# A change to a kernel

A Trainium2 kernel in raw Bass. Each change is traced through the code before it is run; then its result is given, and at the end why.

## The inputs

From the reference program:

~~~python
D_MODEL = 1024
BATCH = 1
SEQ = 256
DEPTH = 1
HEAD_DIM = 64
BLOCK_Q = 128
N_SB_HEADS = 4
DIL_PATTERNS = ((128, 1), (512, 4), (2048, 16))
N_DIL_GROUPS = len(DIL_PATTERNS)
N_DIL_HEADS = 4
N_FOX_HEADS = 4
N_DIFF_HEADS = 4
DIFF_QK_DIM = HEAD_DIM // 2
N_BRANCH = 4
BRANCH_WIDTH = 4 * HEAD_DIM
D_FF = 4 * D_MODEL
RMS_EPS = 1e-6
N_ALIBI = N_DIL_GROUPS * N_DIL_HEADS + N_DIFF_HEADS
SB_W = N_SB_HEADS * HEAD_DIM
DIL_W = N_DIL_GROUPS * N_DIL_HEADS * HEAD_DIM
FOX_W = N_FOX_HEADS * HEAD_DIM
DIFF_QK_W = N_DIFF_HEADS * 2 * DIFF_QK_DIM
DIFF_V_W = N_DIFF_HEADS * HEAD_DIM
GATE_W = N_BRANCH * D_MODEL
SPLIT_SIZES = (SB_W,) * 3 + (DIL_W,) * 3 + (FOX_W,) * 3 + (N_FOX_HEADS,) + (DIFF_QK_W, DIFF_QK_W, DIFF_V_W) + (GATE_W,)
D_IN = sum(SPLIT_SIZES)
SPLIT_OFFSETS = tuple(sum(SPLIT_SIZES[:i + 1]) for i in range(len(SPLIT_SIZES) - 1))
D_MIX = D_MODEL
ATTN_WIDTH = D_MIX // 2
CONV_WIDTH = D_MIX - ATTN_WIDTH
N_HEADS = 8
CONV_KERNEL = 31
MOBA_BLOCK = 256
def setup_inputs(seed=0):
    out = dict(first_inputs(seed))
    for name, value in second_inputs(seed + 1).items():
        if name != "x":
            out[name + "_2"] = value
    return out
def setup_inputs(seed=0):
    import zlib
    import numpy as np
    out = dict(_drawn_inputs(seed))
    spreads = {}
    factors = {'lambda_k1': 2.991,
     'lambda_q2': 5.798,
     'lambda_k2': 5.549,
     'norm1_g_2': 5.032,
     'glu_b_2': 5.659,
     'q_norm_g_2': 8.0,
     'k_norm_g_2': 8.0,
     'dw_b_2': 10.284,
     'conv_ln_g_2': 18.052,
     'conv_ln_b_2': 20.333,
     'norm2_g_2': 3.906}
    for name, (base, spread) in spreads.items():
        noise = np.random.default_rng([zlib.crc32(name.encode()), seed]).standard_normal(out[name].shape)
        drawn = base * np.exp(spread * noise) if base else spread * noise
        out[name] = __import__('jax').numpy.asarray(drawn.astype(out[name].dtype))
    for name, factor in factors.items():
        out[name] = (out[name] * factor).astype(out[name].dtype)
    return out
~~~

## The kernel

This version passes the check below. Parts that the changes do not touch are left out, as marked.

~~~python
import concourse.bass as bass
from concourse import mybir
from contextlib import ExitStack
F32 = mybir.dt.float32
F32R = mybir.dt.float32r
ALU = mybir.AluOpType
ACT = mybir.ActivationFunctionType
AX = mybir.AxisListType
D = 1024
S = 256
EPS = 1e-6
DFF1 = 4096
DFF2 = 2816
NRAW = 4
NSPL = 4
NPC = 4
NEG = -1e30
SLOPES = [2.0 ** (-8.0 * i / 16) for i in range(1, 17)]
SL_DIL = [SLOPES[0:4], SLOPES[8:12], SLOPES[12:16]]
SL_DIFF = SLOPES[4:8]
PAR = {}
CST = {}
def _layout():
# ... lines 24 to 30 stand in the diff
    n = 0
    for name, w in (("ident", 128), ("g_mix", 8), ("maskF", 256)):
        CST[name] = (n, w)
        n += w
    CST["_n0"] = n
    n = 0
    for name, w in (("DD", 1536), ("MB", 384), ("UO", 256), ("LG", 128)):
        CST[name] = (n, w)
        n += w
    CST["_n1"] = n
_layout()
CH1 = [(0, 512), (512, 512), (1024, 512), (1536, 512), (2048, 512), (2560, 512), (3072, 512),
       (3584, 260), (3844, 512), (4356, 256)] + [(4612 + 512 * i, 512) for i in range(8)]
PAIRS = {0: [(0, "qk", 0, 0.125), (256, "qk", 2, 1.0)],
         1: [(0, "v", 0, None), (256, "qk", 4, 0.125)],
         2: [(0, "qk", 6, 0.125), (256, "qk", 8, 0.125)],
         3: [(0, "qk", 12, 1.0), (256, "qk", 14, 1.0)],
         4: [(0, "qk", 10, 1.0), (256, "v", 256, None)],
         5: [(0, "v", 512, None), (256, "v", 768, None)],
         6: [(0, "qk", 16, 0.125), (256, "qk", 18, 1.0)],
         7: [(0, "v", 1024, None)],
         8: [(0, "qk", 20, 32 ** -0.5), (256, "qk", 22, 1.0)],
         9: [(0, "v", 1280, None)]}
CLS = (2, 3, 5)
QP = [(c, col, dst, sc) for c in range(10) for col, kind, dst, sc in PAIRS[c] if kind == "qk"]
VP = {6: (13, 14, 15, 16), 8: (17, 18, 19, 20), 10: (21, 22, 22, 23), 16: (29, 30, 31, 32),
      18: (33, 34, 35, 36), 20: (41, 42, 43, 44), 22: (45, 46, 47, 48)}
CH2 = [(2048, 512), (1536, 512), (0, 512), (512, 512), (1024, 512)]
HC2 = [4, 4, 4, 4, 4, 2]
W_ACC = {(0, 0): 3, (1, 0): 4, (0, 1): 7, (1, 1): 0}
# ... lines 61 to 135 left out
    def wait_ge(self, sem, v):
        if v > self.had.get(sem.num, 0):
            self.e.wait_ge(sem, v)
            self.had[sem.num] = v
# ... lines 140 to 142 left out
def build(nc, ctx, x_d, xt_d, w_in, w_br, w_out, w_up, w_dn, w_in2, w_out2, w_g2, w_u2, w_gu, w_d2, par_d, par2_d, cst_d, tw_d, out_d):
    def sb(name, shape, dt=F32, c=ctx):
        return c.enter_context(nc.sbuf_tensor(name, shape, dt))
# ... lines 146 to 159 left out
    with ExitStack() as r1:
        qk2T = sb("qk2T", [128, 12, S], c=r1)
    with ExitStack() as r2:
        Bhi = sb("Bhi", [128, 8, S], F32R, c=r2)
        Blo = sb("Blo", [128, 8, S], F32R, c=r2)
        gap = ExitStack()
        with ExitStack() as r5:
            LGr = sb("LGr", [128, 128], F32R, c=r5)
        gates = sb("gates", [128, 2, 4096], c=gap)
        r1 = ExitStack()
        qkB = sb("qkB", [128, 8, S], c=r1)
        V = sb("V", [128, 2, 1536], c=r1)
        Sb = sb("Sb", [128, 2, 768], c=r1)
        with ExitStack() as r5:
            LH = sb("LH", [128, 2, 768], F32R, c=r5)
        PT = sb("PT", [128, 2, 768], c=r1)
        cs1 = sb("cs1", [128, N1], c=r1)
        nlf = sb("nlf", [128, 2, 128], c=r1)
        r1.close()
        r3 = ExitStack()
        r4 = ExitStack()
        hhi = sb("hhi", [128, 2, 4, S], F32R, c=r4)
        hlo = sb("hlo", [128, 2, 4, S], F32R, c=r4)
        hT = sb("hT", [128, 2, 4, S], c=r4)
        r4.close()
        tw = sb("tw", [128, 3, 2048], c=r3)
        ust = sb("ust", [128, 2, 2, 512], c=r3)
        V2 = sb("V2", [128, 2, 512], c=r3)
        tg = sb("tg", [128, 2, 512], c=r3)
        rope = sb("rope", [128, 2, 256], c=r3)
# ... lines 190 to 196 stand in the diff
        PT2 = sb("PT2", [128, 2, 512], c=g2)
        S2 = sb("S2", [128, 3, 384], c=g2)
        odd = sb("odd", [128, 2, 144], c=g2)
        g2.close()
    b = [ctx.enter_context(nc.psum_tensor(f"b{i}", [128, 512], F32)) for i in range(3)]
    SS = ctx.enter_context(nc.psum_tensor("SS", [128, 1024], F32))
    TT = ctx.enter_context(nc.psum_tensor("TT", [128, 1024], F32))
    OO = ctx.enter_context(nc.psum_tensor("OO", [128, 512], F32))
    bank = {0: b[0][:], 1: b[1][:], 2: b[2][:], 3: SS[:, 0:512], 4: SS[:, 512:1024],
            5: TT[:, 0:512], 6: TT[:, 512:1024], 7: OO[:]}
    def sem(name):
        return ctx.enter_context(nc.semaphore(name))
    d_raw = [sem(f"d_raw{i}") for i in range(NRAW)]
    d_piece = [sem(f"d_piece{i}") for i in range(4 * NPC)]
    d_xt = [sem(f"d_xt{i}") for i in range(5)]
    d_cs0, d_gain = sem("d_cs0"), sem("d_gain")
    d_x0, d_x1, d_par, d_cst, d_cs1, d_par2, d_tw, d_tw3, d_hp, d_out = [
        sem(n) for n in ("d_x0", "d_x1", "d_par", "d_cst", "d_cs1", "d_par2", "d_tw", "d_tw3", "d_hp",
                         "d_out")]
    s_mm, s_xt, s_tp = sem("s_mm"), sem("s_xt"), sem("s_tp")
    s_sz, s_sc, s_spv = sem("s_sb_scores"), sem("s_sb_sums"), sem("s_sb_pv")
    s_z, s_t, s_o, s_fc = sem("s_scores"), sem("s_pturn"), sem("s_pv"), sem("s_fsum")
    s_ut, s_rt, s_cp = sem("s_uturn"), sem("s_rturn"), sem("s_convpe")
    s_az, s_at, s_ap, s_l1, s_l2 = sem("s_a_scores"), sem("s_a_turn"), sem("s_a_pv"), sem("s_ln1"), sem("s_ln2")
    s_hi, s_xh, s_ev, s_sq = sem("s_whi"), sem("s_xhi"), sem("s_evac"), sem("s_squares")
    s_lx, s_tpa, s_sl, s_sx = sem("s_lamexp"), sem("s_pair_act"), sem("s_sb_ln"), sem("s_sb_exp")
    s_e, s_pc, s_fl, s_sig, s_up = sem("s_exp"), sem("s_pcopy"), sem("s_fln"), sem("s_sigmoid"), sem("s_relu2")
    s_gs, s_rq, s_q2, s_ae, s_ac = sem("s_glusig"), sem("s_rsq"), sem("s_qk2"), sem("s_a_exp"), sem("s_a_copy")
    s_aw, s_ln, s_sg, s_u2 = sem("s_a_write"), sem("s_lnsilu"), sem("s_silu"), sem("s_gateup")
    s_ph = sem("s_phases")
# ... lines 227 to 235 left out
    s_ug, s_rv, s_am, s_al, s_ca, s_cf, s_lv = [
# ... lines 237 to 246 left out
    def pcol(name, i=0, n=1):
        o, w = PAR[name]
        return par[:, o + i:o + i + n]
    ident = cst[:, 0:128]
# ... lines 251 to 348 left out
    XG = {key: i for i, key in enumerate(k for k in X if k[0] in ("N1", "N2", "N3"))}
    RS = {key: i for i, key in enumerate(["r1", "d0", "d1", "r2", "r3", "r4", "q0", "q1", "q2", "q3", "l0", "l1", "r5"])}
    SQ = {key: i for i, key in enumerate([("x", t) for t in range(2)] + [("N1", t, n) for t, n in ORD]
                                         + [("N2", t, n) for t, n in ORD]
                                         + [("N3", t, n) for t, n in ORD])}
    def sum_split(h):
        return LH[:, h % 2, 0:384], LH[:, h % 2, 384:768]
    nsq = nlf[:].rearrange("p t x -> p (t x)")
    mhalf = stat(16)
    ss1, r1v = stat(2), stat(2)
    roots = stat(4)
    r1_, r1q = roots[:, 0:4:2], roots[:, 1:4:2]
    r1d = stat(2)
    VS = PT[:, :, 512:768]
    lamt, lame, lam, nlam, lscr = stat(2), stat(2), stat(1), stat(1), stat(64)
    ff, lf, cumq, e1 = stat(8), stat(8), stat(8), stat(8)
    stat_l = [stat(1) for _ in range(8)]
    stat_m = [stat(2) for _ in range(8)]
    stat_s = [stat(2) for _ in range(8)]
    lc = [stat(1) for _ in range(8)]
    rs4, rv4, rr4 = [stat(4) for _ in range(2)], [stat(4) for _ in range(2)], [stat(4) for _ in range(2)]
    o2, o3, o4, o5 = stat(4), stat(4), stat(4), stat(4)
    smx = {k: (stat(2), stat(2), stat(2)) for k in ("r2", "r3", "r4", "r5")}
    r2_, r3_, r5_ = smx["r2"][2], smx["r3"][2], smx["r5"][2]
    r3s, r4_ = stat(2), stat(2)
    gg = stat(8)
    rqn = [stat(8) for _ in range(2)]
    rp8, rpv, rpr = [stat(8) for _ in range(4)], [stat(8) for _ in range(4)], [stat(8) for _ in range(4)]
    bs, mv, lnv, lnr = [[stat(n) for _ in range(2)] for n in (6, 2, 1, 1)]
    r1c, r1cq = rpv[3][:, 0:4:2], rpv[3][:, 1:4:2]
# ... lines 379 to 385 stand in the diff
    BG1, BG2 = timetable1(), timetable2()
    x_v = x_d.rearrange("(t p) d -> p t d", p=128)
    xt_v = xt_d.rearrange("(k p) s -> p k s", p=128)
    xT = ys[:].rearrange("p t d -> p (t d)").rearrange("p (k s) -> p k s", k=8)
    XP = [(0, 1), (1, 2), (2, 4), (4, 6), (6, 8)]
    XIN = {k: i for i, (a, z_) in enumerate(XP) for k in range(a, z_)}
    o_v = out_d.rearrange("(t p) d -> p t d", p=128)
    qB4 = qkB[:].rearrange("p (r a) q -> p r a q", r=2)
    KTILE = {2: 8, 10: 4, 12: 6, 14: 10, 18: 8, 22: 4}
    def qk_parts(dst):
        if dst in KTILE:
            return [(slice(0, 128), qkA[:, KTILE[dst]:KTILE[dst] + 2, :])]
        if dst == 20:
            return [(slice(32 * b, 32 * b + 32), qB4[32 * b:32 * b + 32, :, b, :]) for b in range(4)]
        if dst == 4:
            return [(slice(64 * b, 64 * b + 64), qB4[64 * b:64 * b + 64, :, 2 * b, :]) for b in range(2)]
        return [(slice(64 * b, 64 * b + 64), qkA[64 * b:64 * b + 64, 2 * b:2 * b + 2, :]) for b in range(2)]
    def dil_cols(qb):
        m = 128 * (qb + 1)
        return [(0, m), (m, m // 2), (m + m // 2, m // 2)]
    def fox_k(h):
        return qkA[:, 8 + h // 2 if h % 2 else 6 + 4 * (h // 2), :]
    def pair_done(dst):
        if dst in VP:
            return s_vt, list(VP).index(dst) + 1
        side = [q[2] for q in QP if q[2] not in VP and (q[2] // 2) % 2 == (dst // 2) % 2]
        return (s_tpd, s_tpa)[(dst // 2) % 2], side.index(dst) + 1
    TP = {i: n for n, i in enumerate(i for i, q in enumerate(QP) if q[2] not in VP)}
    def read_out(c):
        mine = [i for i, q in enumerate(QP) if q[0] <= c]
# ... lines 416 to 452 left out
    def _(e):
# ... lines 454 to 489 left out
        for i in range(NRAW, nu):
# ... lines 491 to 496 left out
            if i == at:
# ... lines 498 to 500 left out
                e.dma_start(par2[:], par2_d).then_inc(d_par2, 16)
            if i == unit_of["p2", 3, 0, 0]:
                w.wait_ge(s_mm, done("dn", 7, 1, 1))
                for q in range(3):
                    e.dma_start(tw[:, q, :], tw_d[:, 2048 * q:2048 * q + 2048]).then_inc(d_tw, 16)
            if i == unit_of["wo2", 0, 1, 0]:
                w.wait_ge(s_ph, 2)
                for k in range(2):
                    e.dma_start(hp[64:128, 2 * k, 0:143], odd[0:64, k, 0:143]).then_inc(d_hp, 16)
                    e.dma_start(hp[0:64, 2 * k + 1, 0:143], odd[64:128, k, 0:143]).then_inc(d_hp, 16)
# ... lines 511 to 516 left out
    def _(e):
        w = Gate(e)
        gone = {}
        def clear(bk):
            if bk in gone:
                w.wait_ge(*gone[bk])
        def turn4(dst, src, n=4, parity=False):
            for k in range(n):
# ... lines 525 to 527 left out
                ins = e.transpose(d, src[:, 128 * k:128 * k + 128], ident)
            return ins
        def turn_x(key, src, n=4, parity=False):
# ... lines 531 to 533 left out
            gone[bk] = (s_xg, XG[key] + 1) if key in XG else (s_xl, X[key] + 1)
# ... lines 535 to 563 left out
        def first_chunk():
# ... lines 565 to 583 left out
            gone[3], gone[4] = (s_ev, 1), (s_ev, 2)
        w.wait_ge(s_warm, 1)
        for i in range(8):
            e.matmul(bank[7], Blo[:, 0, 0:128], Blo[:, 0:1, 0:128].broadcast_to([128, 4, 128]), start=True, stop=True)
# ... lines 588 to 597 left out
        def tp(i):
            c, col, dst, sc = QP[i]
            bk = 5 + (dst // 2) % 2
            w.wait_ge(s_ev, 2 * c + 2)
            clear(bk)
            a = 1024 + 512 * (c % 6) + col
            if c == 3:
                turned = by_head(col // 256)
                for h in range(4):
                    ins = e.transpose(bank[bk][:, 128 * h:128 * h + 128], turned[:, 128 * h:128 * h + 128], ident)
            for j in range(2 if c != 3 else 0):
                for t in range(2):
                    ins = e.transpose(bank[bk][:, 256 * j + 128 * t:256 * j + 128 * t + 128],
                                      gates[:, t, a + 128 * j:a + 128 * j + 128], ident)
            ins.then_inc(s_tp, 1)
            gone[bk] = pair_done(dst)
        def sz(h):
# ... lines 615 to 622 left out
            gone[bk] = (s_sm, h + 1)
        def sc(h, s):
# ... lines 625 to 636 left out
            gone[bk] = (s_su, h + 1)
        def sp(h):
            bk = obank["sb", h] = next_o()
            w.wait_ge(s_ev, 4)
# ... lines 641 to 648 left out
            gone[bk] = (s_so, h + 1)
        def z(n):
# ... lines 651 to 654 left out
            if kind == "dil":
# ... lines 656 to 664 left out
                gone[bk] = (s_zf, n + 1)
# ... lines 666 to 683 left out
            gone[bk] = (s_zf, n + 1)
        def pt(n, s):
# ... lines 686 to 693 left out
            gone[bk] = (s_pc, n + 1)
        def pv(n):
# ... lines 696 to 698 left out
            if kind == "dil":
                wide = 128
                w.wait_ge(s_ev, 12)
                w.wait_ge(s_vs, 1)
                vs = [V[:, kb, 256 + 64 * h:320 + 64 * h].unsqueeze(1).broadcast_to([128, 2, 64]) for kb in range(kn)]
                vs += [V[:, :, 256 + 256 * g + 64 * h:320 + 256 * g + 64 * h] for g in (1, 2)] if qb else \
                    [VS[:, :, 64 * h:64 * h + 64]]
            else:
                w.wait_ge(s_ev, 16 if kind == "fox" else 20)
# ... lines 708 to 716 left out
            gone[bk] = (s_w, n + 1)
        def fc():
# ... lines 719 to 728 left out
            gone[bk] = (s_fq, 1)
# ... lines 730 to 762 left out
        for c in range(1, 18):
            for q, (ui, t) in enumerate(order1(c)):
                if ui == 0 and c > 1:
                    w.wait_ge(s_ev, 2 * (c - 1) + t + 1)
# ... lines 767 to 770 left out
        gone[0], gone[1] = (s_ev, 35), (s_ev, 36)
        for hf in range(2):
            for n in range(4):
                for t in range(2):
# ... lines 775 to 780 left out
                    gone[bk] = (s_mix, 2 * hf + t + 1) if n == 3 else (s_gm, g + 1)
# ... lines 782 to 799 left out
        for k, (t, n) in enumerate(ORD):
# ... lines 801 to 803 left out
            gone[bk] = (s_res, k + 1)
# ... lines 805 to 816 left out
        def down(name, j, key, last, tail=None):
            hi, lo = hhi[:, j % 2], hlo[:, j % 2]
            for k, (n, t) in enumerate(PLAIN):
# ... lines 820 to 824 left out
                if last:
                    gone[bk] = (s_res, 4 + k + 1)
                if tail:
                    tail(k)
        for j in range(8):
            def turn_h(j=j):
                for t in range(2):
                    w.wait_ge(s_up, 2 * j + t + 1)
                    turn_x(("H", j, t), ust[:, j % 2, t, :])
            if j == 0:
                up("up", 0, "N1", Bhi, Blo, lambda q: turn_res("N1", 1, 1) if q == 0 else None)
            else:
                up("up", j, "N1", Bhi, Blo, (lambda q: last_h() if q == 1 else None) if j == 1 else None)
            last_h = turn_h
            gone[1], gone[2] = (s_up, 2 * j + 1), (s_up, 2 * j + 2)
            if j:
                down("dn", j - 1, "H", False, (lambda k: turn_h() if k == 2 else None) if j == 7 else None)
        down("dn", 7, "H", True, lambda k: k and turn_res("N2", *ORD[k - 1]))
        def ut(i, c):
            bk = tbank["u", c, i] = next_t()
            w.wait_ge(s_ev, 36 + (2 if c == 0 else 0) + i + 1)
            clear(bk)
            turn4(bank[bk], ys[:, i, 512 * c:512 * c + 512]).then_inc(s_ut, 1)
            gone[bk] = (s_gs, i + 1) if c else (s_ug, i + 1)
        def rturn(i):
            w.wait_ge(s_ra, i + 1)
            clear(5 + i % 2)
            turn4(bank[5 + i % 2], rope_buf(i)[0]).then_inc(s_rt, 1)
            gone[5 + i % 2] = (s_q2, i + 1)
        def conv(m):
            i = m // 4
            if m == 0:
                w.wait_ge(s_ph, 2)
                w.wait_ge(d_hp, 64)
                w.wait_ge(d_tw, 48)
                clear(7)
# ... lines 861 to 871 stand in the diff
            clear(bk)
            Z, q, k = bank[bk], qk2T[:, 4 * (h % 2) + h // 2, :], qk2T[:, 8 + h // 2, :]
            e.matmul(Z[:, 0:128], q[:, 0:128], k[:, 0:128], start=True, stop=True)
            e.matmul(Z[:, 128:384], q[:, 128:256], k, start=True, stop=True).then_inc(s_az, 1)
            gone[bk] = (s_am, h + 1)
        def at(h):
            bk = tbank["a", h] = next_t()
            w.wait_ge(s_ae, h + 1)
            clear(bk)
            turn4(bank[bk], S2[:, h % 3, :], 3).then_inc(s_at, 1)
            gone[bk] = (s_ac, h + 1)
        def ap(h):
            w.wait_ge(s_ev, 36 + 10)
            w.wait_ge(s_ac, h + 1)
            bk = h % 2
            clear(bk)
            P, v = PT2[:, h % 2, :], V2[:, :, 64 * h:64 * h + 64]
            e.matmul(bank[bk][:, 0:64], P[:, 0:128], v[:, 0, :], start=True, stop=True)
            e.matmul(bank[bk][:, 64:128], P[:, 128:256], v[:, 0, :], start=True, stop=False)
            e.matmul(bank[bk][:, 64:128], P[:, 256:384], v[:, 1, :], start=False, stop=True).then_inc(s_ap, 1)
            gone[bk] = (s_aw, h + 1)
        def stages2(s):
            for name, i in BG2[s]:
                if name == "gt":
                    ut(i, 1)
                elif name == "ut":
                    ut(i, 0)
                elif name == "r2":
                    rturn(i)
        for i in range(5):
            for q, (ui, t) in enumerate(PLAIN):
# ... lines 903 to 907 left out
                gone[bk] = (s_ev, 36 + 2 * i + t + 1)
                if i == 0 and q == 0:
                    turn_res("N2", 1, 1)
                stages2(4 * i + q)
        n_conv = [0]
        def tile_part():
            conv(n_conv[0])
            n_conv[0] += 1
        for k in range(8):
            if k:
                az(k)
                tile_part()
                at(k - 1)
            else:
                tile_part()
                az(k)
            if k < 4:
                tile_part()
            if k > 1:
                ap(k - 2)
        tile_part()
        ap(6)
        at(7)
        tile_part()
        ap(7)
        tile_part()
        for t in range(2):
            key = ("Y", t, 0)
            xbank[key] = next_t()
            w.wait_ge(s_aw, 8)
            turn_x(key, ys[:, t, 0:512])
        tile_part()
        def ln_turn(p):
# ... lines 941 to 953 stand in the diff
            turn4(bank[NBK[p]], ys[:, p, 512:1024]).then_inc(s_l2, 1)
            gone[NBK[p]] = (s_ln, 2)
        def ln_backs():
            ln_back(0)
            ln_back(1)
        for n in range(2):
            for t in range(2):
                bk = W_ACC[t, n]
                w.wait_ge(s_xl, X["Y", t, 0] + 1)
                clear(bk)
                product(("wo2", 0, n, t), Bhi, Blo, 0, t, lambda c0, bk=bk: bank[bk], True, False,
                        between=ln_backs if (n, t) == (1, 0) else None)
                if (n, t) == (0, 0):
                    ln_turn(0)
                    ln_turn(1)
        for k, (t, n) in enumerate(ORD):
            bk = W_ACC[t, n]
            product(("wo2", 1, n, t), Bhi, Blo, 4, t, lambda c0, bk=bk: bank[bk], False, True,
                    at={0: (s_xl, X["Y", t, 1] + 1), 2: (s_xl, X["Y", t, 2] + 1)})
            gone[bk] = (s_res, 8 + k + 1)
            if k:
                turn_res("N3", *ORD[k - 1])
        for j in range(6):
            nk = HC2[j]
            if j == 0:
                up("g", 0, "N3", Ahi, Alo, lambda q: turn_res("N3", 1, 1) if q == 0 else None)
            else:
                up("g", j, "N3", Ahi, Alo)
            if j < 5:
                gone[1], gone[2] = (s_sg, 2 * j + 1), (s_sg, 2 * j + 2)
                up("u", j, None, Ahi, Alo)
            gone[1], gone[2] = (s_u2, 2 * j + 1), (s_u2, 2 * j + 2)
# ... lines 986 to 995 left out
    def _(e):
# ... lines 997 to 1047 left out
        def evac(c, t):
# ... lines 1049 to 1055 left out
            if c >= 10:
# ... lines 1057 to 1060 left out
                e.mul(o, bank[t], r).then_inc(s_ev, 1)
# ... lines 1062 to 1080 left out
            ins.then_inc(s_ev, 1)
# ... lines 1082 to 1127 left out
        def vs():
            k = s_ev, 2 * 5 + 2
# ... lines 1130 to 1178 left out
        def sigmoid(m):
            o = 1024 * (m % 4) + 512 * (m // 4)
            k = 2 * (m % 4) + m // 4
            w.wait_ge(s_ev, 2 * (10 + k) + 2)
# ... lines 1183 to 1245 left out
        for j in range(8):
            for q, (ui, t) in enumerate(PLAIN):
# ... lines 1248 to 1253 left out
                if j == 3 and q == 0:
                    w.wait_ge(d_par2, 16)
                    e.activation(g2row, par2[:, 0:1024], ACT.Square).then_inc(s_g2, 1)
# ... lines 1257 to 1275 left out
        def evac2(i, t):
# ... lines 1277 to 1285 left out
            e.mul(o, bank[P2B[i % 2][t]], r).then_inc(s_ev, 1)
        def gs(t):
            w.wait_ge(s_ut, t + 1)
            for k in range(4):
                ins = e.activation(ca[:, k, 128 * t:128 * t + 128], bank[tbank["u", 1, t]][:, 128 * k:128 * k + 128],
                                   ACT.Sigmoid, bias=pcol("glu_b", 4 + k))
            ins.then_inc(s_gs, 1)
        def ph(t):
# ... lines 1294 to 1296 left out
            for k in range(2):
                u = tg[:, t, 128 * k:128 * k + 128].rearrange("p (u r) -> p r u", r=2)
                for i, p in ((2 * k, 0), (2 * k + 1, 64)):
                    e.copy(hp[p:p + 64, i, u0:u0 + 64], u[p:p + 64, 0, :])
                ins = e.copy(odd[:, k, u0:u0 + 64], u[:, 1, :])
            ins.then_inc(s_ph, 1)
        def r0(i):
            w.wait_ge(s_ev, 36 + 4 + i + 1)
# ... lines 1305 to 1328 left out
        def aw(h):
# ... lines 1330 to 1333 left out
            e.mul(ys[:, 1, 64 * h:64 * h + 64], bank[h % 2][:, 64:128], stat_s[h][:, 1:2]).then_inc(s_aw, 1)
# ... lines 1335 to 1357 left out
        for k in range(10):
            if k < 8:
                am(k)
            if k == 4:
                w.wait_ge(s_cp, 1)
                e.dma_start(tw[:, 0, :], tw_d[:, 3 * 2048:4 * 2048]).then_inc(d_tw3, 16)
# ... lines 1364 to 1369 left out
        def ln_silu():
            e.preload_act_table_set("silu_and_others")
            w.wait_ge(s_l2, 2)
            for q in range(2):
                for k in (2 * q, 2 * q + 1):
                    for p in range(2):
                        ins = e.activation(co[:, k, :].rearrange("p (u r) -> p r u", r=2)[:, p, :],
                                           bank[NBK[p]][:, 128 * k:128 * k + 128], ACT.Silu, bias=pcol("ln_b", k),
                                           scale=pcol("ln_g", k))
# ... lines 1379 to 1422 left out
    def _(e):
# ... lines 1424 to 1452 left out
        def x_gain(key, col, dst):
# ... lines 1454 to 1456 left out
            e.tensor_tensor(dst, ps, col.unsqueeze(2).broadcast_to([128, 4, 128]), ALU.mult).then_inc(s_xg, 1)
        def variance(key, v, src, count):
            e.tensor_scalar(v, src, 1.0 / count, EPS, ALU.mult, ALU.add).then_inc(s_var, 1)
# ... lines 1460 to 1481 left out
        e.tensor_reduce(lamt, lscr.rearrange("p (a b) -> p a b", a=2), AX.X, ALU.add).then_inc(s_lam, 1)
# ... lines 1483 to 1485 left out
        e.tensor_tensor(gg, pcol("g_fin", 0, 8), pcol("g_n1", 0, 8), ALU.mult)
        k_nlam = []
        def lambda_end():
# ... lines 1489 to 1491 left out
            k_nlam.append(own(e.tensor_scalar(nlam, lam, -1.0, -0.2, ALU.mult, ALU.add)))
        def flogit(t):
            w.wait_ge(s_ev, 2 * 7 + t + 1)
            w.wait_ge(s_rs, RS["r1"] + 1)
            e.scalar_tensor_tensor(out=ff[:, 4 * t:4 * t + 4], in0=bank[t][:, 256:260], scalar=r1_[:, t:t + 1],
                                   in1=pcol("b_f", 0, 4), op0=ALU.mult, op1=ALU.add).then_inc(s_f, 1)
# ... lines 1498 to 1510 left out
        def vt(i, m):
            c, col, dst, sc = QP[i]
            w.wait_ge(s_ev, 2 * c + 2)
# ... lines 1514 to 1522 left out
            row = slice(32 * m, 32 * m + 32)
            if c in CLS:
                b = m // 2
                heads = gates[:, b, a:a + 256].rearrange("p (h f x) -> p h f x", h=4, f=2)[:, :, m % 2, :]
                tile = qkB[row, 1:8:2, :] if dst == 6 else qkA[row, 12:16, :]
# ... lines 1528 to 1533 left out
            if dst == 18 and m < 2:
                tile = qkA[row, 6:11:4, :]
            elif dst in KTILE:
                tile = qkA[row, KTILE[dst]:KTILE[dst] + 2, :]
            elif dst == 20:
                tile = qB4[row, :, m, :]
            else:
                o = 2 * (m // 2)
                tile = qkA[row, o:o + 2, :]
# ... lines 1543 to 1547 left out
        def sm(h):
# ... lines 1549 to 1551 left out
            e.tensor_tensor(Sb[:, h % 2, 0:384], bank[zbank["sb", h]][:, 0:384], c1("MB"), ALU.add).then_inc(s_sm, 1)
        def ss(h):
            zm, L = Sb[:, h % 2, 0:384], Sb[:, h % 2, 384:768]
            w.wait_ge(s_sl, h + 1)
            e.scalar_tensor_tensor(out=L, in0=zm, scalar=0.0, in1=L, op0=ALU.max, op1=ALU.add).then_inc(s_ss, 1)
# ... lines 1557 to 1563 left out
            e.tensor_tensor(zm, zm, bank[tbank["sb", h]][:, 0:384], ALU.subtract).then_inc(s_su, 1)
# ... lines 1565 to 1567 left out
                ins = e.tensor_copy(ys[:, qb, 64 * h:64 * h + 64], bank[obank["sb", h]][:, 64 * qb:64 * qb + 64])
            ins.then_inc(s_so, 1)
        def z(n):
# ... lines 1571 to 1579 left out
            if kind == "dil":
                P = Sb[:, n % 2, 0:2 * m]
                for g, (o, mg) in enumerate(dil_cols(qb)):
                    ins = e.scalar_tensor_tensor(
                        out=P[:, o:o + mg], in0=c1("DD", 384 * g + off, mg), scalar=-SL_DIL[g][h],
                        in1=bank[zbank[n]][:, o:o + mg], op0=ALU.mult, op1=ALU.add)
            elif kind == "fox":
                w.wait_ge(s_fq, 1)
                P = Sb[:, n % 2, 0:m]
                ins = e.scalar_tensor_tensor(
                    out=P, in0=bank[zbank[n]][:, 0:m], scalar=cumq[:, 4 * qb + h:4 * qb + h + 1],
                    in1=maskF[:, 256 - m:256], op0=ALU.add, op1=ALU.add)
            else:
                P = Sb[:, n % 2, 0:2 * m]
                for c in range(2):
                    ins = e.scalar_tensor_tensor(
                        out=P[:, m * c:m * c + m], in0=c1("DD", 1152 + off, m), scalar=-SL_DIFF[h],
                        in1=bank[zbank[n]][:, m * c:m * c + m], op0=ALU.mult, op1=ALU.add)
# ... lines 1598 to 1603 left out
        def cb(n):
# ... lines 1605 to 1612 left out
            e.scalar_tensor_tensor(out=P[:, 0:m], in0=P[:, m:2 * m], scalar=co, in1=P[:, 0:m], op0=ALU.mult,
                                   op1=ALU.add).then_inc(s_cb, 1)
# ... lines 1615 to 1649 left out
        def dn(t):
# ... lines 1651 to 1654 left out
            k = own(e.tensor_reduce(rs4[t], nsq.rearrange("p (h d) -> p h d", h=4), AX.X, ALU.add))
            w.wait_ge(s_dve, k)
            variance(f"d{t}", rv4[t], rs4[t], 64)
        def de(t):
            y3 = ys[:, t, 768:1024].rearrange("p (h d) -> p h d", h=4)
            w.wait_ge(s_rs, RS[f"d{t}"] + 1)
            k = own(e.tensor_tensor(y3, y3, rr4[t].unsqueeze(2).broadcast_to([128, 4, 64]), ALU.mult))
            w.wait_ge(s_dve, k)
            e.scalar_tensor_tensor(out=y3, in0=y3, scalar=0.8,
                                   in1=pcol("g_diff", 0, 64).unsqueeze(1).broadcast_to([128, 4, 64]),
# ... lines 1665 to 1709 left out
        def gated(hf, n, t):
# ... lines 1711 to 1726 left out
            e.tensor_tensor(mx, mx, bk, ALU.add).then_inc(s_mix, 1)
# ... lines 1728 to 1737 left out
        def residual(base, t, n):
            xs = xr[:, t, 512 * n:512 * n + 512]
            if base == 8:
                e.scalar_tensor_tensor(out=xs, in0=xs, scalar=r3_[:, t:t + 1], in1=bank[W_ACC[t, n]], op0=ALU.mult,
                                       op1=ALU.add).then_inc(s_res, 1)
                return
            e.tensor_tensor(xs, xs, bank[W_ACC[t, n]], ALU.add).then_inc(s_res, 1)
# ... lines 1745 to 1752 left out
        def out_proj(name, norm, base, gain):
# ... lines 1754 to 1767 left out
            for k, (t, n) in enumerate(ORD):
                w.wait_ge(s_mm, done(name, 1, n, t))
                residual(base, t, n)
                if k:
                    p = ORD[k - 1]
                    gained((norm, *p), pcol(gain, 4 * p[1], 4), lambda: before(name, 1, n, t))
# ... lines 1774 to 1776 left out
        def stats(key, o, sq):
# ... lines 1778 to 1780 left out
            k = own(e.tensor_tensor(sm_, o2v[:, :, 0], o2v[:, :, 1], ALU.add))
            w.wait_ge(s_dve, k)
            variance(key, v, sm_, D)
        def tables():
            w.wait_ge(d_par2, 16)
            for qk in range(2):
                g = par2[:, 1024 + 64 * qk:1088 + 64 * qk]
                for t in range(2):
                    o = (qk * 2 + t) * 64
                    e.tensor_tensor(RT[:, o:o + 64], par2[:, 1152 + 64 * t:1216 + 64 * t], g, ALU.mult)
                    e.tensor_tensor(RT2[:, o:o + 32], par2[:, 1280 + 64 * t:1312 + 64 * t], g[:, 32:64], ALU.mult)
                    ins = e.tensor_tensor(RT2[:, o + 32:o + 64], par2[:, 1312 + 64 * t:1344 + 64 * t], g[:, 0:32],
# ... lines 1793 to 1810 left out
        for j in range(8):
            for q, (ui, t) in enumerate(PLAIN):
# ... lines 1813 to 1817 left out
                if j == 0 and q == 0:
                    gained(("N1", 1, 1), pcol("g_mlp", 4, 4))
# ... lines 1820 to 1839 left out
        def square_sum(t, n):
# ... lines 1841 to 1843 left out
            return own(e.tensor_tensor_reduce(sq, sq, g2row[:, 512 * n:512 * n + 512], 1.0, 0.0, ALU.mult, ALU.add,
                                              o4[:, 2 * t + n:2 * t + n + 1]))
        def stats2():
# ... lines 1847 to 1853 left out
            e.tensor_tensor(sm_, o4v[:, :, 0], o4v[:, :, 1], ALU.add)
# ... lines 1855 to 1862 left out
        def r0(i):
            w.wait_ge(s_rq, i + 1)
            k = own(e.tensor_reduce(rp8[i], tg[:, i % 2, :].rearrange("p (h d) -> p h d", h=8), AX.X, ALU.add))
# ... lines 1866 to 1868 left out
        def ra(i):
# ... lines 1870 to 1874 left out
            cA = RT[:, of:of + 64].unsqueeze(1).broadcast_to([128, 8, 64])
            sA = RT2[:, of:of + 32].unsqueeze(1).broadcast_to([128, 8, 32])
            sB = RT2[:, of + 32:of + 64].unsqueeze(1).broadcast_to([128, 8, 32])
            w.wait_ge(s_ev, 36 + 4 + i + 1)
# ... lines 1879 to 1884 left out
            if qk:
                k_ra[i] = own(e.tensor_tensor(w1, w1, w2, ALU.add))
            else:
                e.tensor_tensor(w1, w1, w2, ALU.add).then_inc(s_ra, 1)
        k_rn = [0, 0]
        def r1(i):
# ... lines 1891 to 1897 left out
            e.tensor_tensor(w13, w13, rpr[i].unsqueeze(2).broadcast_to([128, 8, 64]), ALU.mult).then_inc(s_ra, 1)
        def ug(t):
# ... lines 1900 to 1903 left out
            for k in range(2):
                e.scalar_tensor_tensor(
                    out=ch[:, k, 30 + 128 * t:158 + 128 * t], in0=src[:, 128 * k:128 * k + 128],
                    scalar=pcol("glu_b", k), in1=ca[:, k, 128 * t:128 * t + 128], op0=ALU.add, op1=ALU.mult)
            for k in range(2, 4):
                ins = e.scalar_tensor_tensor(
                    out=tg[:, t, 128 * k - 256:128 * k - 128], in0=src[:, 128 * k:128 * k + 128],
                    scalar=pcol("glu_b", k), in1=ca[:, k, 128 * t:128 * t + 128], op0=ALU.add, op1=ALU.mult)
# ... lines 1912 to 1914 left out
        def conv(n):
            for i in range(n_tap[0], min(n_tap[0] + n, 62)):
                j, k = i // 2, i % 2
                x = ch[:, k, j:j + 256]
                tap = pcol("dw_w", 31 * k + j)
                w.wait_ge(s_dve, k_tap[k])
                if j == 0:
                    w.wait_ge(s_ug, 2)
                    k_tap[k] = own(e.tensor_scalar(ca[:, k, :], x, tap, pcol("dw_b", k), ALU.mult, ALU.add))
                elif j < 30:
                    k_tap[k] = own(e.scalar_tensor_tensor(out=ca[:, k, :], in0=x, scalar=tap, in1=ca[:, k, :],
                                                          op0=ALU.mult, op1=ALU.add))
                else:
                    ev = lambda a: a.rearrange("p (u r) -> p r u", r=2)
                    e.scalar_tensor_tensor(out=cdv[:, k, :].rearrange("p (r u) -> p r u", r=2), in0=ev(x), scalar=tap,
                                           in1=ev(ca[:, k, :]), op0=ALU.mult, op1=ALU.add).then_inc(s_ca, 1)
            n_tap[0] += n
        def am(h):
# ... lines 1933 to 1937 left out
            e.tensor_tensor_reduce(P[:, 0:128], Z[:, 0:128], maskF[:, 128:256], rqn[0][:, h:h + 1], 3e38, ALU.add, ALU.min,
                                   nm[:, 0:1])
            e.tensor_tensor_reduce(P[:, 128:384], Z[:, 128:384], maskF, rqn[1][:, h:h + 1], 3e38, ALU.add, ALU.min,
# ... lines 1941 to 1945 left out
            for name, i in BG2[s]:
                if name == "ra":
                    ra(i)
                elif name == "cv":
                    conv(i)
        for i in range(5):
            for q, (ui, t) in enumerate(PLAIN):
                for name, h in BG2[4 * i + q]:
                    if name == "r1":
                        r1(h)
                    elif name == "r0":
                        r0(h)
                if i == 0 and q == 0:
                    before("p2", 0, ui, t)
                    square_sum(0, 0)
                    square_sum(1, 0)
                    turn2(1, 1)
                    stats2()
                before("p2", i, ui, t)
                stages2(4 * i + q)
                for name, h in BG2[4 * i + q]:
                    if name == "ug":
                        ug(h)
        before("wo2", 0, 0, 0)
        for k in range(10):
            if k < 8:
                am(k)
            if 1 <= k < 9:
                at(k - 1)
            conv((6, 6, 6, 6, 4, 4, 4, 4, 8, 0)[k])
# ... lines 1976 to 1983 stand in the diff
                k = own(e.bn_stats(bs[p], bank[NBK[p]]))
                w.wait_ge(s_dve, k)
                k = own(e.bn_aggr(mv[p], bs[p]))
                w.wait_ge(s_dve, k)
                variance(f"l{p}", lnv[p], mv[p][:, 1:2], 1)
            for p in range(2):
                w.wait_ge(s_rs, RS[f"l{p}"] + 1)
                e.tensor_scalar(ys[:, p, 512:1024], bank[NBK[p]], mv[p][:, 0:1], lnr[p], ALU.subtract,
                                ALU.mult).then_inc(s_lv, 1)
        w.wait_ge(s_pg, 4)
        out_proj("wo2", "N3", 8, "g_n2")
        def gate_up(j, t):
            n = 128 * HC2[j]
            src = bank[1 + t][:, 0:512] if j < 5 else bank[1 + t][:, 256:512]
            w.wait_ge(s_mm, done("u" if j < 5 else "g", j, 1, t))
            w.wait_ge(s_sg, 2 * j + t + 1)
            w.wait_ge(s_rs, RS["r5"] + 1)
            if j >= 2:
                w.wait_ge(*turned(("G", j - 2, t)))
            e.scalar_tensor_tensor(out=ust[:, j % 2, t, 0:n], in0=src, scalar=r5_[:, t:t + 1],
                                   in1=ys[:, t, 0:n], op0=ALU.mult, op1=ALU.mult).then_inc(s_u2, 1)
        def gated_lo(j):
            for t in range(2):
                if j >= 2:
                    w.wait_ge(s_mm, done("d2", j - 2, 1, 1))
                x_lo(("G", j, t), turned_half(("G", j, t)) if ("G", j) in HV else None)
        for j in range(6):
            for q, (ui, t) in enumerate(PLAIN):
                before("g", j, ui, t)
                if j == 1:
                    turn_part(("G", 0), q, (s_u2, 2))
                if j > 1 and q == 0:
# ... lines 2016 to 2018 left out
                if j == 0 and q == 0:
                    gained(("N3", 1, 1), pcol("g_n2", 4, 4))
# ... lines 2021 to 2043 left out
        for t in range(2):
            for n in range(2):
                if (t, n) == (1, 1):
# ... lines 2047 to 2050 left out
                    e.tensor_tensor(xr[:, 1, 768:1024], xr[:, 1, 768:1024], bank[2][:, 0:256],
                                    ALU.add).then_inc(s_res, 1)
# ... lines 2053 to 2056 left out
    def _(e):
# ... lines 2058 to 2078 left out
        for hf in range(2):
            for n in (1, 2):
                for t in range(2):
# ... lines 2082 to 2086 left out
                    e.tensor_tensor(mx, mx, sg, ALU.add).then_inc(s_pm, 1)
        root("r2", r2_, smx["r2"][1], 2)
        w.wait_ge(s_mix, 4)
        e.memset(ch[:, :, 0:30], 0.0)
        e.memset(odd[:, :, 0:15], 0.0)
        e.memset(hp[:, :, 0:15], 0.0).then_inc(s_pad, 1)
# ... lines 2093 to 2099 left out
        for t, n in ORD:
            xs = xr[:, t, 512 * n:512 * n + 512]
            e.tensor_tensor(xs, xs, par2[:, 512 * n:512 * n + 512], ALU.mult).then_inc(s_pg, 1)
# ... lines 2103 to 2107 left out
def _row_order():
    import numpy as np
    return np.arange(S).reshape(2, 64, 2).transpose(0, 2, 1).reshape(S)
def _constants():
    import numpy as np
    q = np.arange(128)
    pair = _row_order().reshape(2, 2, 64)
    ident = np.eye(128, dtype=np.float32)
    tri = np.where(q[None, :] <= q[:, None], 0.0, NEG).astype(np.float32)
    maskF = np.concatenate([np.zeros((128, 128), np.float32), tri], axis=1)
    DDs = []
    for window, dil in ((128, 1), (512, 4), (2048, 16), (10 ** 9, 1)):
        blocks = []
        if dil > 1:
            table = np.zeros((128, 384), np.float32)
            for t in range(2):
                for b in range(2):
                    keys = pair[0:t + 1, b].reshape(-1)
                    dist = pair[t, b][:, None] - keys[None, :]
                    ok = (dist >= 0) & (dist % dil == 0) & (dist <= window)
                    table[64 * b:64 * b + 64, 128 * t:128 * t + keys.size] = np.where(ok, dist, 1e30)
            DDs.append(table)
            continue
        rows = _row_order()[0:128] if window == 128 else q
        for qo, ko in ((0, 0), (128, 0), (128, 128)):
            dist = (rows[:, None] + qo) - (q[None, :] + ko)
            ok = (dist >= 0) & (dist % dil == 0) & (dist <= window)
            blocks.append(np.where(ok, dist, 1e30).astype(np.float32))
        DDs.append(np.concatenate(blocks, axis=1))
    kk, qq = q[:, None], q[None, :]
    strict = np.where(kk < qq, 0.0, NEG).astype(np.float32)
    MB = np.concatenate([strict, np.zeros((128, 128), np.float32), strict], axis=1)
    UO = np.concatenate([(kk <= qq).astype(np.float32), np.ones((128, 128), np.float32)], axis=1)
    LG = (kk >= qq).astype(np.float32)
    return ident, np.concatenate([maskF] + DDs + [MB, UO, LG], axis=1).astype(np.float32)
def _rope():
    import numpy as np
    pos = np.arange(256, dtype=np.float32)
    inv = np.power(np.float32(10000.0), -np.arange(0, 64, 2, dtype=np.float32) / np.float32(64)).astype(np.float32)
    ang = (pos[:, None] * inv[None, :]).astype(np.float32)
    cos, sin = np.cos(ang).astype(np.float32), np.sin(ang).astype(np.float32)
    c = np.concatenate([cos, cos], axis=1)
# ... lines 2150 to 2159 stand in the diff
    m = np.zeros((2, 64, 4, 16, 2, 64), np.float32)
    ch = np.arange(64)
    for i in range(4):
        for s in range(16):
# ... lines 2164 to 2171 stand in the diff
    import concourse.bacc as bacc
    from concourse.bass_utils import run_bass_kernel_spmd
    a = {k: np.asarray(v) for k, v in inputs.items()}
    col = lambda v, n: v.reshape(n, 128).T
    row = lambda v: np.broadcast_to(v.reshape(1, -1), (128, v.size))
    dw = a["dw_w_2"][0].reshape(31, 4, 128).transpose(2, 1, 0).reshape(128, 124)
    par = np.concatenate([
        col(a["mlp_norm_g"], 8), col(a["final_norm_g"], 8), col(a["norm1_g_2"], 8),
# ... lines 2180 to 2188 stand in the diff
    arrays = {
        "x": a["x"][0], "xt": a["x"][0].T, "w_in": w_in, "w_br": a["w_branch"][0].reshape(1024, 1024), "w_out": a["w_out"][0],
        "w_up": a["w_up"][0], "w_dn": a["w_down"][0], "w_in2": a["w_in_2"][0], "w_out2": a["w_out_2"][0],
        "w_g2": a["w_gate_2"][0], "w_u2": a["w_up_2"][0],
        "w_gu": np.concatenate([a["w_gate_2"][0][:, 2560:], a["w_up_2"][0][:, 2560:]], axis=1),
        "w_d2": a["w_down_2"][0],
        "par": par, "par2": par2, "cst": np.concatenate([ident, col(a["mix_norm_g"], 8), tables], axis=1), "tw": _shifts(a["dw_w_2"][0]),
    }
    nc = bacc.Bacc("TRN2", target_bir_lowering=False, num_devices=1, dynamic_dma_scratch_size=1024)
    args, ins = [], {}
    for name, v in arrays.items():
        v = np.ascontiguousarray(v)
        ins["in_" + name] = v
        args.append(nc.dram_tensor("in_" + name, v.shape, mybir.dt.from_np(v.dtype), kind="ExternalInput").ap())
    args.append(nc.dram_tensor("out_0", (S, D), F32, kind="ExternalOutput").ap())
    program(nc, *args)
    r = run_bass_kernel_spmd(nc, [ins], core_ids=[0])
    return r.results[0]["out_0"].reshape(1, S, D)
~~~

## The check

Each version is built for the chip and then run in the instruction-level simulator with its race detector on. The run must end, and the outputs must be finite and agree with the reference within bounds. A version can fail by a data race, a semaphore race, a deadlock, NaN or inf, wrong values, a read of memory that it has not written, or a refusal by the build. The simulator fills memory that was never written with NaN and refuses most reads of bytes that still belong to an earlier tile.

## Change 1, to the kernel above

~~~diff
--- before.py
+++ after.py
@@ -24,7 +24,7 @@
     n = 0
     for name, w in (("g_mlp", 8), ("g_fin", 8), ("g_n1", 8), ("g_n2", 8), ("glu_b", 8),
                     ("dw_w", 124), ("dw_b", 4), ("ln_g", 4), ("ln_b", 4), ("b_f", 4), ("lam", 128),
-                    ("g_diff", 64), ("dwb_ph", 4)):
+                    ("g_diff", 64), ("spare", 4)):
         PAR[name] = (n, w)
         n += w
     PAR["_n"] = n
@@ -190,7 +190,7 @@
         r3.close()
         gap.close()
         g2 = ExitStack()
-        par2 = sb("par2", [128, 1024 + 128 + 256], c=g2)
+        par2 = sb("par2", [128, 1024 + 128 + 256 + 256], c=g2)
         ch = sb("ch", [128, 2, 288], c=g2)
         hp = sb("hp", [128, 4, 144], c=g2)
         ca = sb("ca", [128, 4, S], c=g2)
@@ -379,7 +379,7 @@
     RT, RT2 = rope[:, 0, :], rope[:, 1, :]
     g2row = PT2[:].rearrange("p a b -> p (a b)")
     NT, NSH = 4, 16
-    cph = ca[:, 2:4, :].rearrange("p k t -> p (k t)").rearrange("p (i u) -> p i u", i=NT)
+    dwb_row = par2[:, 1408:1664]
     cdv = ust[:, 1, 0, :].rearrange("p (k t) -> p k t", k=2)
     co = ust[:, 0, :, :].rearrange("p a b -> p (a b)").rearrange("p (k t) -> p k t", k=4)
     NBK = {0: 1, 1: 2}
@@ -861,11 +861,11 @@
             if m == 12:
                 w.wait_ge(d_tw3, 16)
             for j in range(4 * (m % 4), 4 * (m % 4) + 4):
-                ins = e.matmul(bank[7][:, 128 * i:128 * i + 128], tw[:, i % 3, 128 * j:128 * j + 128],
-                               hp[:, i, j:j + 128], start=j == 0, stop=j == NSH - 1)
+                ins = e.matmul(bank[7][:, 128 * i:128 * i + 128], hp[:, i, j:j + 128],
+                               tw[:, i % 3, 128 * j:128 * j + 128], start=j == 0, stop=j == NSH - 1)
             if m % 4 == 3:
                 ins.then_inc(s_cp, 1)
-                gone[7] = (s_cf, 1)
+                gone[7] = (s_cf, 2)
         def az(h):
             bk = zbank["a", h] = 3 + h % 2
             w.wait_ge(s_q2, 4)
@@ -941,13 +941,9 @@
             bk = NBK[p]
             clear(bk)
             w.wait_ge(s_ca, 2)
+            w.wait_ge(s_cf, p + 1)
             for k in range(2):
-                e.transpose(bank[bk][:, 128 * k:128 * k + 128], cdv[:, k, 128 * p:128 * p + 128], ident)
-            w.wait_ge(s_cf, 1)
-            for i in range(NT):
-                q = 64 * (p ^ (i % 2))
-                ins = e.matmul(bank[bk][:, 256 + 64 * i:320 + 64 * i], cph[:, i, :], ident[:, q:q + 64],
-                               start=True, stop=True)
+                ins = e.transpose(bank[bk][:, 128 * k:128 * k + 128], cdv[:, k, 128 * p:128 * p + 128], ident)
             ins.then_inc(s_l1, 1)
         def ln_back(p):
             w.wait_ge(s_lv, p + 1)
@@ -1976,8 +1972,12 @@
         x_lo(("Y", 0, 0))
         x_lo(("Y", 1, 0))
         w.wait_ge(s_cp, NT)
-        e.tensor_tensor(cph, bank[7].rearrange("p (i u) -> p i u", i=NT),
-                        pcol("dwb_ph", 0, NT).unsqueeze(2).broadcast_to([128, NT, 128]), ALU.add).then_inc(s_cf, 1)
+        w.wait_ge(s_aw, 8)
+        w.wait_ge(s_ev, 36 + 10)
+        taps = bank[7].rearrange("p (i r c) -> p r i c", i=NT, r=2)
+        for p in range(2):
+            e.tensor_tensor(bank[NBK[p]][:, 256:512].rearrange("p (i c) -> p i c", i=NT), taps[:, p],
+                            dwb_row.rearrange("p (i c) -> p i c", i=NT), ALU.add).then_inc(s_cf, 1)
         def ln():
             for p in range(2):
                 w.wait_ge(s_l1, p + 1)
@@ -2150,10 +2150,6 @@
     s = np.concatenate([-sin, sin], axis=1)
     lay = lambda a: a.reshape(2, 128, 64).transpose(1, 0, 2).reshape(128, 128)
     return lay(c), lay(s)
-def _phases(v):
-    import numpy as np
-    c = v[:, 256:].reshape(-1, 4, 64)
-    return np.concatenate([c, c], axis=2).transpose(0, 2, 1)
 def _shifts(dw):
     import numpy as np
     c = dw[:, 256:].reshape(31, 4, 64)
@@ -2164,8 +2160,7 @@
             for r in range(2):
                 for p in range(2):
                     if 0 <= 2 * s + r - p <= 30:
-                        a, b = (r, p) if i % 2 == 0 else (1 - r, 1 - p)
-                        m[a, ch, i, s, b, ch] = c[2 * s + r - p, i]
+                        m[r if i % 2 == 0 else 1 - r, ch, i, s, p, ch] = c[2 * s + r - p, i]
     return m.reshape(128, 4 * 16 * 128)
 def kernel(**inputs):
     import numpy as np
@@ -2180,9 +2175,10 @@
         col(a["norm2_g_2"], 8), col(a["glu_b_2"], 8), dw, col(a["dw_b_2"], 4), col(a["conv_ln_g_2"], 4),
         col(a["conv_ln_b_2"], 4), row(a["b_forget"]), row(a["lambda_q1"]), row(a["lambda_q2"]),
         row(a["lambda_k1"]), row(a["lambda_k2"]), row(a["diff_norm_g"]),
-        _phases(a["dw_b_2"][0, None])[0]], axis=1)
+        np.zeros((128, 4), np.float32)], axis=1)
     cosT, sinT = _rope()
-    par2 = np.concatenate([row(a["final_norm_g"]), row(a["q_norm_g_2"]), row(a["k_norm_g_2"]), cosT, sinT], axis=1)
+    par2 = np.concatenate([row(a["final_norm_g"]), row(a["q_norm_g_2"]), row(a["k_norm_g_2"]), cosT, sinT,
+                           row(a["dw_b_2"][0, 256:])], axis=1)
     ident, tables = _constants()
     w_in = a["w_in"][0].copy()
     w_in[:, 1536:2304] = np.roll(a["w_in"][0][:, 1536:2304], -256, axis=1)
~~~

### Trace

1. Hunks in order.
- PAR: "dwb_ph" renamed "spare", same width 4; offsets unchanged.
- `par2` grows by 256 fp32 columns, to 1664.
- `cph` (a view of `ca[:, 2:4]`) removed; `dwb_row = par2[:, 1408:1664]` added.
- PE `conv`: operands swapped, `hp` stationary, `tw` moving, output bank 7; `gone[7]` becomes `(s_cf, 2)`.
- PE `ln_turn`: waits `s_cf >= p + 1`; the four `cph` matmuls into columns 256:512 of `bank[NBK[p]]` removed; `s_l1` now rides on the second transpose.
- VectorE: new waits `s_aw >= 8`, `s_ev >= 46`; two adds from bank 7 into `bank[NBK[p]][:, 256:512]` (banks 1, 2), each incrementing `s_cf`.
- Host: `_phases` removed, `_shifts` column index changed, `par` padded with zeros, `par2` extended.

2. Space. `par2` grows by 256 × 4 = 1024 bytes per partition; `ch`, `hp`, `ca`, `PT2`, `S2`, `odd` move up by that amount. The group `g2` opens after `gap.close()`, so it starts where the released `gap` region began. Its printed total: par2 6656, ch 2304, hp 2304, ca 4096, PT2 4096, S2 4608, odd 1152, together 25216 bytes. `gates` alone is 2 × 4096 × 4 = 32768 bytes, so the group should still lie inside the bytes of `gates` and short of `hhi`, `tw`, `ust`. The peak does not rise.

3. Who writes `dwb_row`? `e.dma_start(par2[:], par2_d).then_inc(d_par2, 16)` fills the whole tile. Host width: 1024 + 64 + 64 + 128 + 128 = 1408, plus `dw_b_2[0, 256:]`, 512 − 256 = 256, gives 1664. VectorE waits `d_par2 >= 16` in `tables()`, needed for the rotary step well before the new adds. Is the region overwritten? `g2row` lands in `PT2`, the tables in `rope`; the printed lines only read `par2`. The 256 new columns cover bytes where `ch` stood before, still inside `gates`; the wait ahead of this DMA (lines 498 to 500) is left out.

4. Conv values. Old: `tw.T @ hp` gives out[(b, c), u]. New: `hp.T @ tw` gives out[u, (p, c)], K = 128 partitions, M = 128, N = 128. Row half `a` of `tw` must match the phase in that half of `hp`. For even i, `hp[0:64, 2k]` gets phase 0 by copy and `hp[64:128, 2k]` gets `odd[0:64, k]`: a = r. For odd i, `hp[64:128]` holds phase 0 and `hp[0:64]` the odd phase: a = 1 − r. The new line keeps `r if i % 2 == 0 else 1 - r`. Tap check: `hp` column u + s holds token 2(u + s − 15) + r; output token 2u + p; tap = 2s + r − p, as coded. The column half is now plainly p, so bank 7 column is 128i + 64p + c. `"p (i r c) -> p r i c"` with i = 4, r = 2, c = 64 and `taps[:, p]` selects exactly that.

5. Destination values. The old matmul put channel 64i + c of phase p, token row u, at column 256 + 64i + c of `bank[NBK[p]]`. The new add writes the same place with shape [128, 4, 64], and bias `dwb_row[64i + c] = dw_b[256 + 64i + c]`. Partition u matches the transposes of `cdv[:, k, 128p:128p+128]`, laid out `(r u)`. The layouts agree.

6. Accumulation in bank 7. m = 0..3 is group i = 0 (j = 0..15), `start` at j = 0; m = 4 opens i = 1 and so on to m = 15. The Trainium skill, PSUM — Partial Sum Buffer, states that a starting matmul clears bits for the whole bank but not data. Each group is complete before the next starts, so finished columns keep their sums. `s_cp` counts 1..4 at m = 3, 7, 11, 15, matching `NT`. Does the `tw[:, 0]` reload still hold? It waits `s_cp >= 1`, carried by the last matmul reading slot 0, and m = 12 waits `d_tw3`.

7. Operand legality. The same page allows VectorE one PSUM tensor input; here in0 is PSUM, in1 is SBUF, and the output is fp32 PSUM in another bank. All patterns keep 128 partitions in dim 0 with two free dims. `hp[:, i, j:j+128]` as stationary reaches column 15 + 127 = 142, inside the written 0:143, element-aligned. Dtypes of both matmul operands are those of before.

8. Earlier users of bank 1. `ap(h)` writes bank h % 2, `aw(h)` reads it on ScalarE. `s_aw` is incremented once per head by ScalarE alone, so `s_aw >= 8` covers `aw(7)` and, through it, `ap(7)`, the last writer of bank 1. Can the wait block? ScalarE's `aw` needs PE's `ap`, placed before `ln_turn`, and VectorE's `am`/`at`, placed before the new wait in the k loop. No cycle forms.

9. Earlier users of bank 2. The projection chunks are evacuated by `evac2` from `P2B`, ten increments after 36, so `s_ev >= 46` covers them all; `ap` uses the same constant. `P2B` itself is left out. `az` uses banks 3, 4; `rturn` 5, 6. The banks given by `next_t()` are left out; `s_aw >= 8` follows every `at` copy in any case.

10. PE against the two VectorE writes. Could PE touch bank 1 or 2 meanwhile? After the last `conv`, PE runs `product` into `W_ACC[0, 0] = 3`, then `ln_turn(0)`, which waits `s_cf >= 1` before transposing into bank 1. VectorE may then be writing bank 2 and reading bank 7: different banks. `ln_turn(1)` waits `s_cf >= 2`. `clear(bk)` still comes first.

11. Bank 7 reuse. `W_ACC[0, 1] = 7`; at n = 1, t = 0 `clear(7)` waits `s_cf >= 2`, after both reads. `s_cf` has one incrementing engine and waits 1, 2, 2. Deadlock? The adds need `s_cp >= 4`; the sixteenth `tile_part()` precedes `ln_turn`. Count: 8 + 4 in the loop, then 4, total 16.

12. Do the transposes spoil columns 256:512? They are fp32, write 0:256 only, and clear bits, not data. Nothing accumulates onto the VectorE data.

13. VectorE neighbours. The two adds write different banks. `bn_stats` reads columns written by the same engine; it waits `s_l1 >= p + 1`, which follows PE's wait on `s_cf >= p + 1`, so the read is semaphore-ordered after the write's completion. `ln_back` overwrites the bank only after `s_lv`.

14. Removed block. Its only wait, `s_cf >= 1`, has moved up. With `cph` gone, `ca[:, 2:4]` has one writer fewer.

15. Weighing. No fault was followed to a failure. The riskiest new access is VectorE's write into banks 1 and 2, closed behind by `w.wait_ge(s_aw, 8)` and `w.wait_ge(s_ev, 36 + 10)`, and ahead by `w.wait_ge(s_cf, p + 1)`. Residual risk lies in the shifted `g2` addresses and the unprinted bank choices. The version is expected to pass.

Verdict before the run: it passes the check (chance of passing: 82 in 100).

### Result

The version passed the check. It also gave the right result on a Trainium2 chip.

## Why change 1 passed

A near version failed with a data race:

~~~text
PsumBankConflict: PSUM bank conflict (core 0): PE WRITE(b1) and the earlier DVE WRITE(b1) both use PSUM bank 1, partitions 0-31, and nothing orders them: the earlier instruction is DVE instruction #767 and engine PE is only synchronized with DVE instructions through #765.
Prior Instruction I-6748 : DVE TensorTensor wait:S[s_evac]>=46 out=[dt.float32@b1_set+256:[[512, 128], [1, 256]]] in=[dt.float32@OO_set:[[512, 128], [128, 4], [1, 64]], dt.float32@par2_set+1408:[[1664, 128], [1, 256]]] op=AluOpType.add  update:S[s_convfin]++1
[cut]
~~~

From that version to this one:

~~~diff
--- before.py
+++ after.py
@@ -25,5 +25,5 @@
     for name, w in (("g_mlp", 8), ("g_fin", 8), ("g_n1", 8), ("g_n2", 8), ("glu_b", 8),
                     ("dw_w", 124), ("dw_b", 4), ("ln_g", 4), ("ln_b", 4), ("b_f", 4), ("lam", 128),
-                    ("g_diff", 64), ("dwb_ph", 4)):
+                    ("g_diff", 64), ("spare", 4)):
         PAR[name] = (n, w)
         n += w
@@ -942,4 +942,5 @@
             clear(bk)
             w.wait_ge(s_ca, 2)
+            w.wait_ge(s_cf, p + 1)
             for k in range(2):
                 ins = e.transpose(bank[bk][:, 128 * k:128 * k + 128], cdv[:, k, 128 * p:128 * p + 128], ident)
@@ -1981,5 +1982,4 @@
             for p in range(2):
                 w.wait_ge(s_l1, p + 1)
-                w.wait_ge(s_cf, p + 1)
                 k = own(e.bn_stats(bs[p], bank[NBK[p]]))
                 w.wait_ge(s_dve, k)
@@ -2151,8 +2151,4 @@
     lay = lambda a: a.reshape(2, 128, 64).transpose(1, 0, 2).reshape(128, 128)
     return lay(c), lay(s)
-def _phases(v):
-    import numpy as np
-    c = v[:, 256:].reshape(-1, 4, 64)
-    return np.concatenate([c, c], axis=2).transpose(0, 2, 1)
 def _shifts(dw):
     import numpy as np
@@ -2180,5 +2176,5 @@
         col(a["conv_ln_b_2"], 4), row(a["b_forget"]), row(a["lambda_q1"]), row(a["lambda_q2"]),
         row(a["lambda_k1"]), row(a["lambda_k2"]), row(a["diff_norm_g"]),
-        _phases(a["dw_b_2"][0, None])[0]], axis=1)
+        np.zeros((128, 4), np.float32)], axis=1)
     cosT, sinT = _rope()
     par2 = np.concatenate([row(a["final_norm_g"]), row(a["q_norm_g_2"]), row(a["k_norm_g_2"]), cosT, sinT,
~~~

In `ln_turn`'s use of banks 1 and 2, the change gives them two writers on different engines. VectorE adds the conv taps into `bank[NBK[p]][:, 256:512]`, and PE transposes `cdv` into columns 0:256 of the same bank. The deciding rule comes from the Trainium skill, PSUM — Partial Sum Buffer: two engines on one bank and quadrant at once collide even at disjoint columns, so guards go by bank, not by address.

The line that keeps this right is `w.wait_ge(s_cf, p + 1)` in `ln_turn`, ahead of the transposes. The near version had that wait only on VectorE, in `ln()` before `bn_stats`. It ordered the read there but left PE free. Its message names the p = 0 add, I-6748, which waits `S[s_evac]>=46` and writes `b1_set+256` from `OO_set` and `par2_set+1408`. The message is cut before it names the later PE write; in the printed code, the first PE write to bank 1 after the last `conv` is the first transpose of `ln_turn(0)`. Before the change both halves of the bank were written by PE.

With the wait on PE, `s_l1 >= p + 1` follows `s_cf >= p + 1`, so the wait dropped from `ln()` is implied. On a chip the near version risks a collision error and a lost write (not run).

The trace in hindsight. Step 10 decided it: PE's transposes into banks 1 and 2 wait `s_cf >= p + 1`, the line the near version lacked on PE. Step 13 covers the wait no longer needed in `ln()`.

Steps 2 and 3 rested on left-out allocations and the left-out wait before the `par2` DMA. Step 4 rested on the unprinted `u0`, step 8 on partly printed `aw` and `at`, and step 9 on `P2B` and `next_t()`. Step 10 did not mention `turn_x` of the keys `("Y", t, 0)` on `next_t()` banks; it comes before the last `tile_part()`, so the adds, which wait `s_cp >= NT`, follow it. The pass with the race detector on settles these doubts for the check, and the chip run confirms the values.

To carry over. When a change moves part of a PSUM bank's writes from PE to VectorE, check that every PE write to that bank, at other columns too, is ordered against the VectorE write by a semaphore. A wait placed only before the later reader does not hold PE back.
